# A change to a kernel

A Trainium2 kernel in Tile. Each change is traced through the code before it is run; then its result is given, and at the end why.

## The reference

~~~python
import numpy as np
def setup_inputs():
    num_nodes, num_edges, dim = 4096, 65536, 128
    src = np.random.randint(0, num_nodes, size=num_edges)
    dst = np.random.randint(0, num_nodes, size=num_edges)
    return {
        "node_features": np.random.randn(num_nodes, dim).astype(np.float32),
        "edge_index_src": src.astype(np.int32),
        "edge_index_dst": dst.astype(np.int32),
    }
def reference(node_features: np.ndarray, edge_index_src: np.ndarray,
              edge_index_dst: np.ndarray) -> np.ndarray:
    num_nodes, dim = node_features.shape
    output = np.zeros((num_nodes, dim), dtype=np.float32)
    for i in range(len(edge_index_src)):
        output[edge_index_dst[i]] += node_features[edge_index_src[i]]
    return output
import numpy as _np_drawn
_drawn = setup_inputs
def setup_inputs():
    _np_drawn.random.seed(219964988)
    return _drawn()
~~~

## The kernel

This version passes the check below.

~~~python
from contextlib import ExitStack
import concourse.bass as bass
import concourse.tile as tile
from concourse import bass_utils, mybir
from concourse._compat import with_exitstack
from concourse.masks import make_identity, make_lower_triangular
P = 128
F32 = mybir.dt.float32
BF16 = mybir.dt.bfloat16
I32 = mybir.dt.int32
U16 = mybir.dt.uint16
OP = mybir.AluOpType
AX = mybir.AxisListType
NB = 32
NCH = 24
NJ = 22
NQ = NCH // 4
GD = 8
CODE0 = 0x2000
@with_exitstack
def kernel_body(
    ctx: ExitStack,
    tc: tile.TileContext,
    node_features: bass.AP,
    edge_index_src: bass.AP,
    edge_index_dst: bass.AP,
    out: bass.AP,
):
    nc = tc.nc
    N, D = node_features.shape
    E = edge_index_src.shape[0]
    T = E // P
    src32 = edge_index_src.tensor.reshape([E]).bitcast(I32)
    dst32 = edge_index_dst.tensor.reshape([E]).bitcast(I32)
    cst = ctx.enter_context(tc.tile_pool(name="cst", bufs=1))
    flagp = ctx.enter_context(tc.tile_pool(name="flagp", bufs=1))
    fmax = flagp.tile([P, 8], F32, name="fmax")
    flag_i = flagp.tile([1, 1], I32, name="flag_i")
    ident = cst.tile([P, P], F32, name="ident")
    make_identity(nc, ident[:])
    with ExitStack() as fast:
        fast.enter_context(tc.manual_schedule())
        _fast(fast, tc, node_features, src32, dst32, out, cst, ident, fmax, flag_i, T)
    over = nc.values_load(flag_i[0:1, 0:1], min_val=0, max_val=1)
    with tc.If(over > 0):
        _general(tc, node_features, edge_index_src, edge_index_dst, out, ident)
def _fast(ctx, tc, X, src32, dst32, out, cst, ident, fmax, flag_i, T):
    nc = tc.nc
    V, S, G, PE = nc.vector, nc.scalar, nc.gpsimd, nc.tensor
    sb1 = ctx.enter_context(tc.tile_pool(name="sb1", bufs=1))
    sb2 = ctx.enter_context(tc.tile_pool(name="sb2", bufs=2))
    ps = ctx.enter_context(tc.tile_pool(name="ps", bufs=2, space=bass.MemoryType.PSUM))
    NT = NCH * NJ
    raw = sb1.tile([P, 7 * NT], I32, name="raw", tag="cum")
    rawd = raw[:, :2 * NT].rearrange("p (t w) -> p t w", w=2)
    raws = raw[:, 2 * NT:4 * NT].rearrange("p (t w) -> p t w", w=2)
    blk_i = raw[:, 4 * NT:5 * NT]
    code_i = raw[:, 5 * NT:6 * NT]
    sblk_i = raw[:, 6 * NT:]
    nc.sync.dma_start(out=rawd[:, :T, :], in_=bass.AP(dst32, 0, [[2 * T, P], [2, T], [1, 2]]))
    nc.scalar.dma_start(out=raws[:, :T, :], in_=bass.AP(src32, 0, [[2 * T, P], [2, T], [1, 2]]))
    V.memset(rawd[:, T:, :], 4096)
    V.memset(raws[:, T:, :], 0)
    identb = cst.tile([P, P], BF16, name="identb")
    V.tensor_copy(out=identb[:], in_=ident[:])
    before = cst.tile([P, P], BF16, name="before")
    G.memset(before[:], 1.0)
    G.affine_select(out=before[:], in_=before[:], pattern=[[1, P]], base=0,
                    channel_multiplier=-1, compare_op=OP.is_gt, fill=0.0)
    iota = cst.tile([P, P], U16, name="iota")
    G.iota(iota[:], pattern=[[1, P]], base=0, channel_multiplier=0)
    x3 = cst.tile([P, NB, 3, P], BF16, name="x3")
    d_lo = rawd[:, :, 0]
    s_lo = raws[:, :, 0]
    kd = sb1.tile([P, NCH * NJ], BF16, name="kd")
    kb = sb1.tile([P, NQ, NJ, 4], BF16, name="kb")
    ka = sb1.tile([P, NQ, NJ, 4], U16, name="ka")
    V.tensor_single_scalar(out=blk_i, in_=d_lo, scalar=7, op=OP.logical_shift_right)
    V.tensor_copy(out=kd[:], in_=blk_i)
    V.tensor_scalar(out=code_i, in0=s_lo, scalar1=127, scalar2=7,
                    op0=OP.bitwise_and, op1=OP.logical_shift_left)
    V.scalar_tensor_tensor(out=code_i, in0=d_lo, scalar=127, in1=code_i,
                           op0=OP.bitwise_and, op1=OP.bitwise_or)
    V.tensor_single_scalar(out=sblk_i, in_=s_lo, scalar=7, op=OP.logical_shift_right)
    def by_quad(t):
        return t.rearrange("p (j q l) -> p q j l", q=NQ, l=4)
    S.activation(out=kb[:], in_=by_quad(sblk_i), func=mybir.ActivationFunctionType.Copy, bias=1.0)
    S.activation(out=ka[:], in_=by_quad(code_i), func=mybir.ActivationFunctionType.Copy,
                 bias=float(CODE0))
    kab = ka[:].bitcast(BF16)
    JQ = NJ * NQ
    oh1 = sb1.tile([P, JQ, NB, 4], BF16, name="oh1", tag="oh")
    kdv = kd[:].rearrange("p (m l) -> p m l", l=4)
    psb = [ps.tile([P, 1024], F32, name=f"psb{h}", tag="psA") for h in range(2)]
    for b in range(NB):
        V.tensor_single_scalar(out=oh1[:, :, b, :], in_=kdv, scalar=float(b), op=OP.is_equal)
    for h in range(2):
        for j in range(NJ):
            PE.matmul(out=psb[h][:, :384], lhsT=before[:],
                      rhs=oh1[:, j * NQ:(j + 1) * NQ, 16 * h:16 * h + 16, :],
                      start=j == 0, stop=j == NJ - 1)
    v1 = {}
    def spread1(q):
        v1[q] = sb2.tile([P, NJ, 2, NB, 4], BF16, name="v1", tag="t1")
        ohq = oh1[:].rearrange("p (j q) b l -> p q j b l", q=NQ)[:, q]
        for k, key in ((0, kab), (1, kb[:])):
            V.tensor_tensor(out=v1[q][:, :, k], in0=ohq,
                            in1=key[:, q, :, None, :].to_broadcast([P, NJ, NB, 4]), op=OP.mult)
    spread1(0)
    cum1 = sb1.tile([P, NJ, NQ, NB, 4], BF16, name="cum1", tag="cum")
    oh1j = oh1[:].rearrange("p (j q) b l -> p j (q b l)", q=NQ)
    cum1j = cum1[:].rearrange("p j q b l -> p j (q b l)")
    for h in range(2):
        S.copy(out=cum1[:, 0, :, 16 * h:16 * h + 16, :],
               in_=psb[h][:, :384].rearrange("p (q b l) -> p q b l", q=NQ, b=16))
    for j in range(1, NJ):
        V.tensor_tensor(out=cum1j[:, j], in0=cum1j[:, j - 1], in1=oh1j[:, j - 1], op=OP.add)
    HJ = NJ // 2
    rank1 = sb1.tile([P, NQ, NJ, 4, 2], BF16, name="rank1")
    for h in range(2):
        js = slice(h * HJ, (h + 1) * HJ)
        V.tensor_tensor(out=cum1j[:, js], in0=cum1j[:, js], in1=oh1j[:, js], op=OP.mult)
        psr = ps.tile([P, 512], F32, name="psr", tag="misc")
        for b in range(NB):
            PE.matmul(out=psr[:, :HJ * NCH], lhsT=identb[:],
                      rhs=cum1[:, js, :, b, :].rearrange("p j q l -> p (j q) l"),
                      start=b == 0, stop=b == NB - 1)
        for k in range(2):
            S.copy(out=rank1[:, :, js, :, k],
                   in_=psr[:, :HJ * NCH].rearrange("p (j q l) -> p q j l", q=NQ, l=4))
    spread1(1)
    V.tensor_reduce(out=fmax[:, 0:1], in_=rank1[:].rearrange("p q j l k -> p (q j l k)"),
                    op=OP.max, axis=AX.X)
    sa = sb1.tile([P, NCH, NB], BF16, name="sa")
    sbk = sb1.tile([P, NCH, NB], BF16, name="sbk")
    def onehot(dst, keys2, n):
        V.tensor_tensor(
            out=dst.rearrange("p i (m k) -> p i m k", k=2),
            in0=iota[:, None, :].to_broadcast([P, n, P]).rearrange("p i (m k) -> p i m k", k=2),
            in1=keys2[:, :, None, :].to_broadcast([P, n, P // 2, 2]), op=OP.is_equal)
    for q in range(NQ):
        if q > 1:
            spread1(q)
        p1 = sb2.tile([P, NJ * 4, P], BF16, name="p1", tag="t2")
        onehot(p1[:], rank1[:, q].rearrange("p j l k -> p (j l) k"), NJ * 4)
        psm = ps.tile([P, 512], F32, name="psm", tag="misc")
        for l in range(4):
            js = [j for j in range(NJ) if j * NCH + q * 4 + l < T]
            for j in js:
                PE.matmul(out=psm[:, l * 64:(l + 1) * 64], lhsT=p1[:, j * 4 + l, :],
                          rhs=v1[q][:, j, :, :, l].rearrange("p k b -> p (k b)"),
                          start=j == js[0], stop=j == js[-1])
        pv = psm[:, :256].rearrange("p (l k b) -> p l k b", l=4, k=2)
        S.copy(out=sa[:, q * 4:q * 4 + 4, :], in_=pv[:, :, 0, :])
        S.copy(out=sbk[:, q * 4:q * 4 + 4, :], in_=pv[:, :, 1, :])
    for i in range(0, NB, 8):
        xf = sb2.tile([P, 8, P], F32, name="xf")
        nc.sync.dma_start(out=xf[:], in_=X[i * P:(i + 8) * P, :].rearrange("(s p) f -> p s f", p=P))
        for v in range(3):
            S.copy(out=x3[:, i:i + 8, v, :], in_=xf[:])
            if v < 2:
                V.tensor_tensor(out=xf[:], in0=xf[:], in1=x3[:, i:i + 8, v, :], op=OP.subtract)
    state = {}
    def pass2(g):
        d0 = g * GD
        ov2 = sb1.tile([P, 2, NCH, NB, GD], BF16, name="ov2", tag="oh")
        oh2, v2 = ov2[:, 0], ov2[:, 1]
        for s in range(NB):
            V.tensor_single_scalar(out=oh2[:, :, s, :], in_=sbk[:, :, d0:d0 + GD],
                                   scalar=float(s + 1), op=OP.is_equal)
        psb2 = ps.tile([P, 512], F32, name="psb2", tag="misc")
        for c in range(NCH):
            PE.matmul(out=psb2[:, :NB * GD], lhsT=before[:], rhs=oh2[:, c],
                      start=c == 0, stop=c == NCH - 1)
        cum2 = sb1.tile([P, NCH, NB, GD], BF16, name="cum2", tag="cum")
        S.copy(out=cum2[:, 0], in_=psb2[:, :NB * GD].rearrange("p (s d) -> p s d", s=NB))
        yield
        V.tensor_tensor(out=v2, in0=oh2,
                        in1=sa[:, :, None, d0:d0 + GD].to_broadcast([P, NCH, NB, GD]), op=OP.mult)
        yield
        for c in range(1, NCH):
            V.tensor_tensor(out=cum2[:, c], in0=cum2[:, c - 1], in1=oh2[:, c - 1], op=OP.add)
        V.tensor_tensor(out=cum2[:], in0=cum2[:], in1=oh2, op=OP.mult)
        psr = ps.tile([P, 512], F32, name="psr2", tag="misc")
        for s in range(NB):
            PE.matmul(out=psr[:, :NCH * GD], lhsT=identb[:], rhs=cum2[:, :, s, :],
                      start=s == 0, stop=s == NB - 1)
        rank2 = sb2.tile([P, GD, NCH, 2], BF16, name="rank2")
        for k in range(2):
            S.copy(out=rank2[:, :, :, k],
                   in_=psr[:, :NCH * GD].rearrange("p (c d) -> p d c", d=GD))
        yield
        V.tensor_reduce(out=fmax[:, 1 + g:2 + g], in_=rank2[:].rearrange("p d c k -> p (d c k)"),
                        op=OP.max, axis=AX.X)
        ps2 = None
        pa = sb2.tile([P, GD, NB], BF16, name="pa")
        slo2 = sb2.tile([P, GD, NB, 2], U16, name="slo2")
        dlo2 = sb2.tile([P, GD, NB, 2], U16, name="dlo2")
        for half in range(2):
            ps2 = ps.tile([P, 512], F32, name="ps2", tag="misc")
            for d in range(half * 4, half * 4 + 4):
                p2 = sb2.tile([P, NCH, P], BF16, name="p2")
                onehot(p2[:], rank2[:, d], NCH)
                for c in range(NCH):
                    PE.matmul(out=ps2[:, (d % 4) * NB:(d % 4 + 1) * NB], lhsT=p2[:, c, :],
                              rhs=v2[:, c, :, d], start=c == 0, stop=c == NCH - 1)
            hs = slice(half * 4, half * 4 + 4)
            S.copy(out=pa[:, hs], in_=ps2[:, :4 * NB].rearrange("p (d s) -> p d s", d=4))
            if half == 0:
                yield
        pau = pa[:].bitcast(U16).rearrange("p d s -> p (d s)")[:, :, None].to_broadcast(
            [P, GD * NB, 2])
        V.tensor_scalar(out=slo2[:].rearrange("p d s k -> p (d s) k"), in0=pau, scalar1=7,
                        scalar2=None, op0=OP.logical_shift_right)
        V.tensor_single_scalar(out=dlo2[:].rearrange("p d s k -> p (d s) k"), in_=pau,
                               scalar=127, op=OP.bitwise_and)
        state[g] = (slo2, dlo2)
        yield
    iotas = cst.tile([P, P], U16, name="iotas")
    G.iota(iotas[:], pattern=[[1, P]], base=CODE0 >> 7, channel_multiplier=0)
    def onehots(d):
        g, dd = divmod(d, GD)
        slo2, dlo2 = state[g]
        oh = sb2.tile([P, 2, NB, P], BF16, name="oh", tag="t2")
        ohs, ohd = oh[:, 0], oh[:, 1]
        for dst, io, keys in ((ohs, iotas, slo2), (ohd, iota, dlo2)):
            V.tensor_tensor(
                out=dst.rearrange("p i (m k) -> p i m k", k=2),
                in0=io[:, None, :].to_broadcast([P, NB, P]).rearrange("p i (m k) -> p i m k", k=2),
                in1=keys[:, dd, :, None, :].to_broadcast([P, NB, P // 2, 2]), op=OP.is_equal)
        return ohs, ohd
    def blocks(k, oh, a):
        psa = ps.tile([P, 1024], F32, name="psa", tag="psA")
        for i in range(8):
            s = k * 8 + i
            PE.matmul(out=psa[:, i * P:(i + 1) * P], lhsT=oh[0][:, s, :], rhs=oh[1][:, s, :],
                      start=True, stop=True)
        S.copy(out=a[:, k * 8:k * 8 + 8, :], in_=psa[:].rearrange("p (s m) -> p s m", s=8))
    def product(k, a, pso):
        for s in range(k * 8, k * 8 + 8):
            for v in range(3):
                PE.matmul(out=pso[:, :P], lhsT=a[:, s, :], rhs=x3[:, s, v, :],
                          start=s == 0 and v == 0, stop=s == NB - 1 and v == 2)
    def finish(d, pso):
        res = sb2.tile([P, P], F32, name="res")
        S.copy(out=res[:], in_=pso[:, :P])
        nc.sync.dma_start(out=out[d * P:(d + 1) * P, :], in_=res[:])
    for _ in pass2(0):
        pass
    gen = None
    prev = None
    for d in range(NB):
        if d % GD == 0:
            for _ in gen or ():
                pass
            gen = pass2(d // GD + 1) if d // GD + 1 < NB // GD else None
        oh = onehots(d)
        if gen is not None:
            next(gen, None)
        a = sb2.tile([P, NB, P], BF16, name="a", tag="t1")
        pso = ps.tile([P, 512], F32, name="pso", tag="pso")
        for k in range(4):
            blocks(k, oh, a)
            if prev is not None:
                product(k, prev[1], prev[2])
        if prev is not None:
            finish(prev[0], prev[2])
        prev = (d, a, pso)
    for k in range(4):
        product(k, prev[1], prev[2])
    finish(prev[0], prev[2])
    fall = cst.tile([P, 1], F32, name="fall")
    V.tensor_reduce(out=fall[:], in_=fmax[:, :1 + NB // GD], op=OP.max, axis=AX.X)
    psf = ps.tile([P, 512], F32, name="psf", tag="misc")
    PE.transpose(out=psf[:1, :P], in_=fall[:], identity=ident[:])
    fone = cst.tile([1, 1], F32, name="fone")
    V.tensor_reduce(out=fone[:], in_=psf[:1, :P], op=OP.max, axis=AX.X)
    V.tensor_single_scalar(out=flag_i[:], in_=fone[:], scalar=127.5, op=OP.is_gt)
def _general(tc, X, edge_src, edge_dst, out, ident):
    nc = tc.nc
    N, D = X.shape
    E = edge_src.shape[0]
    with ExitStack() as ctx:
        sb = ctx.enter_context(tc.tile_pool(name="gsb", bufs=1))
        ps = ctx.enter_context(tc.tile_pool(name="gps", bufs=1, space=bass.MemoryType.PSUM))
        strictL = sb.tile([P, P], F32, name="strictL")
        make_lower_triangular(nc, strictL[:], val=1.0, diag=False)
        zt = sb.tile([P, D], F32, name="zt")
        nc.vector.memset(zt[:], 0.0)
        for i in range(N // P):
            nc.gpsimd.dma_start(out=out[i * P:(i + 1) * P, :], in_=zt[:])
        idx = []
        for name, e in (("src", edge_src), ("dst", edge_dst)):
            h = e.tensor.reshape([E]).bitcast(I32)
            idx.append(bass.AP(h, 0, [[2 * P, E // P], [2, P], [1, 1]]))
        with tc.For_i(0, E // P, 1) as j:
            src_col = sb.tile([P, 1], I32, name="src_col")
            dst_col = sb.tile([P, 1], I32, name="dst_col")
            nc.gpsimd.dma_start(out=src_col[:], in_=idx[0][bass.ds(j, 1)].rearrange("o p w -> (o p) w"))
            nc.gpsimd.dma_start(out=dst_col[:], in_=idx[1][bass.ds(j, 1)].rearrange("o p w -> (o p) w"))
            rows = sb.tile([P, D], F32, name="rows")
            nc.gpsimd.indirect_dma_start(
                out=rows[:], out_offset=None, in_=X[:, :],
                in_offset=bass.IndirectOffsetOnAxis(ap=src_col[:, :1], axis=0))
            dst_f = sb.tile([P, 1], F32, name="dst_f")
            nc.vector.tensor_copy(out=dst_f[:], in_=dst_col[:])
            dst_t = ps.tile([P, P], F32, name="dst_t")
            nc.tensor.transpose(out=dst_t[:], in_=dst_f[:].to_broadcast([P, P]), identity=ident[:])
            dst_row = sb.tile([P, P], F32, name="dst_row")
            nc.vector.tensor_copy(out=dst_row[:], in_=dst_t[:])
            same = sb.tile([P, P], F32, name="same")
            nc.vector.tensor_tensor(out=same[:], in0=dst_f[:].to_broadcast([P, P]),
                                    in1=dst_row[:], op=OP.is_equal)
            earlier = sb.tile([P, P], F32, name="earlier")
            nc.vector.tensor_tensor(out=earlier[:], in0=same[:], in1=strictL[:], op=OP.mult)
            cnt = sb.tile([P, 1], F32, name="cnt")
            nc.vector.tensor_reduce(out=cnt[:], in_=earlier[:], op=OP.add, axis=AX.X)
            first = sb.tile([P, 1], F32, name="first")
            nc.vector.tensor_single_scalar(out=first[:], in_=cnt[:], scalar=0.0, op=OP.is_equal)
            sums = ps.tile([P, D], F32, name="sums")
            nc.tensor.matmul(out=sums[:], lhsT=same[:], rhs=rows[:], start=True, stop=True)
            m = sb.tile([P, D], F32, name="m")
            nc.vector.tensor_copy(out=m[:], in_=sums[:])
            use_f = sb.tile([P, 1], F32, name="use_f")
            nc.vector.tensor_scalar(out=use_f[:], in0=dst_f[:], scalar1=float(-N), scalar2=None,
                                    op0=OP.add)
            nc.vector.tensor_scalar(out=use_f[:], in0=use_f[:], scalar1=first[:, :1],
                                    scalar2=float(N), op0=OP.mult, op1=OP.add)
            use = sb.tile([P, 1], I32, name="use")
            nc.vector.tensor_copy(out=use[:], in_=use_f[:])
            nc.gpsimd.indirect_dma_start(
                out=out[:, :], out_offset=bass.IndirectOffsetOnAxis(ap=use[:, :1], axis=0),
                in_=m[:], in_offset=None, compute_op=OP.add, bounds_check=N - 1,
                oob_is_err=False)
_INS = ['node_features', 'edge_index_src', 'edge_index_dst']
_OUTS = [((4096, 128), 'float32')]
def kernel(**inputs):
    import numpy as _np
    import concourse.bacc as _bacc
    import concourse.tile as _tile
    from concourse import mybir as _mybir
    from concourse.bass_utils import run_bass_kernel_spmd as _run
    nc = _bacc.Bacc("TRN2", target_bir_lowering=False, num_devices=1)
    arrays, args = {}, []
    for name in _INS:
        a = _np.ascontiguousarray(inputs[name])
        if a.dtype.kind in "iu":
            a = a.astype(_np.int64)
        arrays[f"in_{name}_dram"] = a
        args.append(nc.dram_tensor(f"in_{name}_dram", a.shape, _mybir.dt.from_np(a.dtype), kind="ExternalInput").ap())
    for i, (shape, dtype) in enumerate(_OUTS):
        dt = _mybir.dt.from_np(_np.dtype(dtype))
        args.append(nc.dram_tensor(f"out_{i}_dram", shape, dt, kind="ExternalOutput").ap())
    with _tile.TileContext(nc) as tc:
        kernel_body(tc, *args)
    r = _run(nc, [arrays], core_ids=[0])
    got = tuple(r.results[0][f"out_{i}_dram"] for i in range(len(_OUTS)))
    return got[0]
~~~

## The check

Each version is built for the chip and then run in the instruction-level simulator with its race detector on. The run must end, and the outputs must be finite and agree with the reference within bounds. A version can fail by a data race, a semaphore race, a deadlock, NaN or inf, wrong values, a read of memory that it has not written, or a refusal by the build. The simulator fills memory that was never written with NaN and refuses most reads of bytes that still belong to an earlier tile. Tile gives a tile its slot at its first write; tiles of one tag take their slots in the order in which the code first writes them, while other ready work may be reordered; a deadlock over slots is found when the kernel is built.

## Change 1, to the kernel above

~~~diff
--- before.py
+++ after.py
@@ -14,9 +14,13 @@
 NB = 32
 NCH = 24
 NJ = 22
+NH = NCH // 2
 NQ = NCH // 4
-GD = 8
+QH = NQ // 2
 CODE0 = 0x2000
+KG = 10
+GROUPS = (6, 8, 8)
+GE = 2
 @with_exitstack
 def kernel_body(
     ctx: ExitStack,
@@ -34,24 +38,28 @@
     dst32 = edge_index_dst.tensor.reshape([E]).bitcast(I32)
     cst = ctx.enter_context(tc.tile_pool(name="cst", bufs=1))
     flagp = ctx.enter_context(tc.tile_pool(name="flagp", bufs=1))
+    dram = ctx.enter_context(tc.tile_pool(name="dram", bufs=1, space=bass.MemoryType.DRAM))
     fmax = flagp.tile([P, 8], F32, name="fmax")
     flag_i = flagp.tile([1, 1], I32, name="flag_i")
+    x3d = dram.tile([N, 3 * P], BF16, name="x3d")
     ident = cst.tile([P, P], F32, name="ident")
     make_identity(nc, ident[:])
     with ExitStack() as fast:
         fast.enter_context(tc.manual_schedule())
-        _fast(fast, tc, node_features, src32, dst32, out, cst, ident, fmax, flag_i, T)
+        _fast(fast, tc, node_features, src32, dst32, out, ident, fmax, flag_i, x3d, T)
     over = nc.values_load(flag_i[0:1, 0:1], min_val=0, max_val=1)
     with tc.If(over > 0):
         _general(tc, node_features, edge_index_src, edge_index_dst, out, ident)
-def _fast(ctx, tc, X, src32, dst32, out, cst, ident, fmax, flag_i, T):
+def _fast(ctx, tc, X, src32, dst32, out, ident, fmax, flag_i, x3d, T):
     nc = tc.nc
     V, S, G, PE = nc.vector, nc.scalar, nc.gpsimd, nc.tensor
+    COPY = mybir.ActivationFunctionType.Copy
     sb1 = ctx.enter_context(tc.tile_pool(name="sb1", bufs=1))
     sb2 = ctx.enter_context(tc.tile_pool(name="sb2", bufs=2))
+    xg = ctx.enter_context(tc.tile_pool(name="xg", bufs=6))
     ps = ctx.enter_context(tc.tile_pool(name="ps", bufs=2, space=bass.MemoryType.PSUM))
     NT = NCH * NJ
-    raw = sb1.tile([P, 7 * NT], I32, name="raw", tag="cum")
+    raw = sb1.tile([P, 7 * NT], I32, name="raw", tag="c1")
     rawd = raw[:, :2 * NT].rearrange("p (t w) -> p t w", w=2)
     raws = raw[:, 2 * NT:4 * NT].rearrange("p (t w) -> p t w", w=2)
     blk_i = raw[:, 4 * NT:5 * NT]
@@ -61,22 +69,50 @@
     nc.scalar.dma_start(out=raws[:, :T, :], in_=bass.AP(src32, 0, [[2 * T, P], [2, T], [1, 2]]))
     V.memset(rawd[:, T:, :], 4096)
     V.memset(raws[:, T:, :], 0)
-    identb = cst.tile([P, P], BF16, name="identb")
+    NX = 4
+    BX = NB // NX
+    xf = []
+    for i in range(NX):
+        xf.append(xg.tile([P, BX, P], F32, name="xf", tag="xg"))
+        nc.sync.dma_start(out=xf[i][:], in_=X[i * BX * P:(i + 1) * BX * P, :].rearrange(
+            "(s p) f -> p s f", p=P))
+    identb = sb1.tile([P, P], BF16, name="identb")
+    before = sb1.tile([P, P], BF16, name="before")
+    ones = sb1.tile([P, P], BF16, name="ones")
+    upto = sb1.tile([P, P], BF16, name="upto")
+    iota = sb1.tile([P, P], U16, name="iota")
+    iotas = sb1.tile([P, P], U16, name="iotas")
     V.tensor_copy(out=identb[:], in_=ident[:])
-    before = cst.tile([P, P], BF16, name="before")
-    G.memset(before[:], 1.0)
-    G.affine_select(out=before[:], in_=before[:], pattern=[[1, P]], base=0,
+    G.memset(ones[:], 1.0)
+    G.affine_select(out=before[:], in_=ones[:], pattern=[[1, P]], base=0,
                     channel_multiplier=-1, compare_op=OP.is_gt, fill=0.0)
-    iota = cst.tile([P, P], U16, name="iota")
+    G.affine_select(out=upto[:], in_=ones[:], pattern=[[-1, P]], base=0,
+                    channel_multiplier=1, compare_op=OP.is_ge, fill=0.0)
     G.iota(iota[:], pattern=[[1, P]], base=0, channel_multiplier=0)
-    x3 = cst.tile([P, NB, 3, P], BF16, name="x3")
+    G.iota(iotas[:], pattern=[[1, P]], base=CODE0 >> 7, channel_multiplier=0)
+    p2b = [sb1.tile([P, NCH, P], BF16, name=f"p2b{i}") for i in range(2)]
+    for t in p2b:
+        G.memset(t[:, :NH, 64:], 0.0)
+        G.memset(t[:, NH:, :64], 0.0)
     d_lo = rawd[:, :, 0]
     s_lo = raws[:, :, 0]
-    kd = sb1.tile([P, NCH * NJ], BF16, name="kd")
+    kdh = [sb1.tile([P, NJ, NH], BF16, name=f"kd{h}") for h in range(2)]
     kb = sb1.tile([P, NQ, NJ, 4], BF16, name="kb")
     ka = sb1.tile([P, NQ, NJ, 4], U16, name="ka")
     V.tensor_single_scalar(out=blk_i, in_=d_lo, scalar=7, op=OP.logical_shift_right)
-    V.tensor_copy(out=kd[:], in_=blk_i)
+    for h in range(2):
+        V.tensor_copy(out=kdh[h][:], in_=blk_i.rearrange("p (j c) -> p j c", c=NCH)[
+            :, :, h * NH:(h + 1) * NH])
+    oh1 = [sb1.tile([P, NJ, QH, NB, 4], BF16, name=f"oh1{h}", tag=f"o{h}") for h in range(2)]
+    cum1 = [None, None]
+    def oh1s(h):
+        for b in range(NB):
+            V.tensor_single_scalar(
+                out=oh1[h][:].rearrange("p j q b l -> p (j q) b l")[:, :, b, :],
+                in_=kdh[h][:].rearrange("p j (q l) -> p (j q) l", l=4),
+                scalar=float(b), op=OP.is_equal)
+    oh1s(0)
+    oh1s(1)
     V.tensor_scalar(out=code_i, in0=s_lo, scalar1=127, scalar2=7,
                     op0=OP.bitwise_and, op1=OP.logical_shift_left)
     V.scalar_tensor_tensor(out=code_i, in0=d_lo, scalar=127, in1=code_i,
@@ -84,151 +120,231 @@
     V.tensor_single_scalar(out=sblk_i, in_=s_lo, scalar=7, op=OP.logical_shift_right)
     def by_quad(t):
         return t.rearrange("p (j q l) -> p q j l", q=NQ, l=4)
-    S.activation(out=kb[:], in_=by_quad(sblk_i), func=mybir.ActivationFunctionType.Copy, bias=1.0)
-    S.activation(out=ka[:], in_=by_quad(code_i), func=mybir.ActivationFunctionType.Copy,
-                 bias=float(CODE0))
+    x3 = sb1.tile([P, NB, 3, P], BF16, name="x3")
+    def x_part(i, v):
+        S.copy(out=x3[:, i * BX:(i + 1) * BX, v, :], in_=xf[i][:])
+        if v < 2:
+            G.tensor_tensor(out=xf[i][:], in0=xf[i][:], in1=x3[:, i * BX:(i + 1) * BX, v, :],
+                            op=OP.subtract)
+        else:
+            nc.sync.dma_start(
+                out=x3d[i * BX * P:(i + 1) * BX * P, :].rearrange("(s p) w -> p s w", p=P),
+                in_=x3[:, i * BX:(i + 1) * BX, :, :].rearrange("p s v f -> p s (v f)"))
+    for i in range(NX):
+        x_part(i, 0)
+    later = {(0, 3): (0, 1), (0, 7): (1, 1), (0, 11): (2, 1), (0, 15): (3, 1),
+             (0, 19): (0, 2), (1, 1): (1, 2), (1, 5): (2, 2), (1, 9): (3, 2)}
+    def counts(h):
+        cum1[h] = sb1.tile([P, NJ, QH, NB, 4], BF16, name=f"cum1{h}", tag=f"c{h}")
+        flat = [t[h][:].rearrange("p j q b l -> p j (q b l)") for t in (cum1, oh1)]
+        for j in range(NJ):
+            if j % 2 == 0:
+                psc = ps.tile([P, 1024], F32, name="psc", tag="psA")
+            o = psc[:, (j % 2) * 512:(j % 2) * 512 + 384]
+            todo = [(before, flat[1][:, j])]
+            if j >= 1:
+                todo.append((ones, flat[1][:, j - 1]))
+            if j >= 2:
+                todo += [(upto, flat[1][:, j - 2]), (identb, flat[0][:, j - 2])]
+            for i, (w, rhs) in enumerate(todo):
+                PE.matmul(out=o, lhsT=w[:], rhs=rhs, start=i == 0, stop=i == len(todo) - 1)
+            S.copy(out=flat[0][:, j], in_=o)
+            if (h, j) == (0, 0):
+                S.activation(out=kb[:], in_=by_quad(sblk_i), func=COPY, bias=1.0)
+                S.activation(out=ka[:], in_=by_quad(code_i), func=COPY, bias=float(CODE0))
+            if (h, j) in later:
+                x_part(*later[h, j])
+    counts(0)
     kab = ka[:].bitcast(BF16)
-    JQ = NJ * NQ
-    oh1 = sb1.tile([P, JQ, NB, 4], BF16, name="oh1", tag="oh")
-    kdv = kd[:].rearrange("p (m l) -> p m l", l=4)
-    psb = [ps.tile([P, 1024], F32, name=f"psb{h}", tag="psA") for h in range(2)]
-    for b in range(NB):
-        V.tensor_single_scalar(out=oh1[:, :, b, :], in_=kdv, scalar=float(b), op=OP.is_equal)
-    for h in range(2):
-        for j in range(NJ):
-            PE.matmul(out=psb[h][:, :384], lhsT=before[:],
-                      rhs=oh1[:, j * NQ:(j + 1) * NQ, 16 * h:16 * h + 16, :],
-                      start=j == 0, stop=j == NJ - 1)
     v1 = {}
     def spread1(q):
         v1[q] = sb2.tile([P, NJ, 2, NB, 4], BF16, name="v1", tag="t1")
-        ohq = oh1[:].rearrange("p (j q) b l -> p q j b l", q=NQ)[:, q]
         for k, key in ((0, kab), (1, kb[:])):
-            V.tensor_tensor(out=v1[q][:, :, k], in0=ohq,
+            V.tensor_tensor(out=v1[q][:, :, k], in0=oh1[q // QH][:, :, q % QH],
                             in1=key[:, q, :, None, :].to_broadcast([P, NJ, NB, 4]), op=OP.mult)
-    spread1(0)
-    cum1 = sb1.tile([P, NJ, NQ, NB, 4], BF16, name="cum1", tag="cum")
-    oh1j = oh1[:].rearrange("p (j q) b l -> p j (q b l)", q=NQ)
-    cum1j = cum1[:].rearrange("p j q b l -> p j (q b l)")
-    for h in range(2):
-        S.copy(out=cum1[:, 0, :, 16 * h:16 * h + 16, :],
-               in_=psb[h][:, :384].rearrange("p (q b l) -> p q b l", q=NQ, b=16))
-    for j in range(1, NJ):
-        V.tensor_tensor(out=cum1j[:, j], in0=cum1j[:, j - 1], in1=oh1j[:, j - 1], op=OP.add)
+    rank1 = [sb1.tile([P, QH, 4, NJ, 2], BF16, name=f"rank1{h}") for h in range(2)]
     HJ = NJ // 2
-    rank1 = sb1.tile([P, NQ, NJ, 4, 2], BF16, name="rank1")
-    for h in range(2):
-        js = slice(h * HJ, (h + 1) * HJ)
-        V.tensor_tensor(out=cum1j[:, js], in0=cum1j[:, js], in1=oh1j[:, js], op=OP.mult)
-        psr = ps.tile([P, 512], F32, name="psr", tag="misc")
-        for b in range(NB):
-            PE.matmul(out=psr[:, :HJ * NCH], lhsT=identb[:],
-                      rhs=cum1[:, js, :, b, :].rearrange("p j q l -> p (j q) l"),
-                      start=b == 0, stop=b == NB - 1)
-        for k in range(2):
-            S.copy(out=rank1[:, :, js, :, k],
-                   in_=psr[:, :HJ * NCH].rearrange("p (j q l) -> p q j l", q=NQ, l=4))
-    spread1(1)
-    V.tensor_reduce(out=fmax[:, 0:1], in_=rank1[:].rearrange("p q j l k -> p (q j l k)"),
-                    op=OP.max, axis=AX.X)
+    def ranks(h):
+        for i in range(2):
+            js = slice(i * HJ, (i + 1) * HJ)
+            V.tensor_tensor(out=cum1[h][:, js], in0=cum1[h][:, js], in1=oh1[h][:, js], op=OP.mult)
+            psr = ps.tile([P, 512], F32, name="psr", tag="misc")
+            for b in range(NB):
+                PE.matmul(out=psr[:, :HJ * NH], lhsT=identb[:],
+                          rhs=cum1[h][:, js, :, b, :].rearrange("p j q l -> p (j q) l"),
+                          start=b == 0, stop=b == NB - 1)
+            for k in range(2):
+                S.copy(out=rank1[h][:, :, :, js, k],
+                       in_=psr[:, :HJ * NH].rearrange("p (j q l) -> p q l j", q=QH, l=4))
     sa = sb1.tile([P, NCH, NB], BF16, name="sa")
     sbk = sb1.tile([P, NCH, NB], BF16, name="sbk")
-    def onehot(dst, keys2, n):
+    def onehot(dst, keys2, n, m=P, io=None):
+        io = (io or iota)[:, None, :m].to_broadcast([P, n, m])
         V.tensor_tensor(
             out=dst.rearrange("p i (m k) -> p i m k", k=2),
-            in0=iota[:, None, :].to_broadcast([P, n, P]).rearrange("p i (m k) -> p i m k", k=2),
-            in1=keys2[:, :, None, :].to_broadcast([P, n, P // 2, 2]), op=OP.is_equal)
-    for q in range(NQ):
-        if q > 1:
-            spread1(q)
-        p1 = sb2.tile([P, NJ * 4, P], BF16, name="p1", tag="t2")
-        onehot(p1[:], rank1[:, q].rearrange("p j l k -> p (j l) k"), NJ * 4)
+            in0=io.rearrange("p i (m k) -> p i m k", k=2),
+            in1=keys2[:, :, None, :].to_broadcast([P, n, m // 2, 2]), op=OP.is_equal)
+    def move1(q):
         psm = ps.tile([P, 512], F32, name="psm", tag="misc")
         for l in range(4):
+            if l % 2 == 0:
+                p1 = sb2.tile([P, 2, NJ, P], BF16, name="p1", tag="t2")
+            onehot(p1[:, l % 2], rank1[q // QH][:, q % QH, l], NJ)
             js = [j for j in range(NJ) if j * NCH + q * 4 + l < T]
             for j in js:
-                PE.matmul(out=psm[:, l * 64:(l + 1) * 64], lhsT=p1[:, j * 4 + l, :],
+                PE.matmul(out=psm[:, l * 64:(l + 1) * 64], lhsT=p1[:, l % 2, j, :],
                           rhs=v1[q][:, j, :, :, l].rearrange("p k b -> p (k b)"),
                           start=j == js[0], stop=j == js[-1])
         pv = psm[:, :256].rearrange("p (l k b) -> p l k b", l=4, k=2)
         S.copy(out=sa[:, q * 4:q * 4 + 4, :], in_=pv[:, :, 0, :])
         S.copy(out=sbk[:, q * 4:q * 4 + 4, :], in_=pv[:, :, 1, :])
-    for i in range(0, NB, 8):
-        xf = sb2.tile([P, 8, P], F32, name="xf")
-        nc.sync.dma_start(out=xf[:], in_=X[i * P:(i + 8) * P, :].rearrange("(s p) f -> p s f", p=P))
-        for v in range(3):
-            S.copy(out=x3[:, i:i + 8, v, :], in_=xf[:])
-            if v < 2:
-                V.tensor_tensor(out=xf[:], in0=xf[:], in1=x3[:, i:i + 8, v, :], op=OP.subtract)
-    state = {}
+    gidx = sb1.tile([P, NCH, KG], I32, name="gidx")
+    gkey = sb1.tile([P, NCH, KG, 2], U16, name="gkey")
+    gt1 = sb1.tile([P, 4, KG], I32, name="gt1")
+    gt2 = sb1.tile([P, 4, KG], U16, name="gt2")
+    gt3 = sb1.tile([P, 4, KG], F32, name="gt3")
+    def gather_keys(q):
+        cs = slice(q * 4, q * 4 + 4)
+        code = sa[:, cs, :KG].bitcast(U16)
+        V.tensor_single_scalar(out=gt2[:], in_=code, scalar=7, op=OP.logical_shift_right)
+        V.tensor_copy(out=gt1[:], in_=gt2[:])
+        V.scalar_tensor_tensor(out=gt3[:], in0=sbk[:, cs, :KG], scalar=128.0, in1=gt1[:],
+                               op0=OP.mult, op1=OP.add)
+        V.tensor_scalar(out=gidx[:, cs, :], in0=gt3[:], scalar1=-float(P + (CODE0 >> 7)),
+                        scalar2=0.0, op0=OP.add, op1=OP.max)
+        V.tensor_scalar(out=gt3[:], in0=sbk[:, cs, :KG], scalar1=0.5, scalar2=128.0,
+                        op0=OP.is_lt, op1=OP.mult)
+        V.tensor_single_scalar(out=gt2[:], in_=code, scalar=127, op=OP.bitwise_and)
+        for k in range(2):
+            V.tensor_tensor(out=gkey[:, cs, :, k], in0=gt3[:], in1=gt2[:], op=OP.add)
+    rows = {}
+    def gather(d, q):
+        t = xg.tile([P, 4, 3 * P], BF16, name="rows", tag="xg")
+        for l in range(4):
+            G.indirect_dma_start(
+                out=t[:, l, :], out_offset=None, in_=x3d[:, :],
+                in_offset=bass.IndirectOffsetOnAxis(ap=gidx[:, q * 4 + l, d:d + 1], axis=0))
+        rows[d, q] = t
+    psg = {}
+    def gather_sum(d, q):
+        oh = sb2.tile([P, 4, P], BF16, name="ohg", bufs=6)
+        onehot(oh[:], gkey[:, q * 4:q * 4 + 4, d, :], 4)
+        if q == 0:
+            psg[d] = ps.tile([P, 512], F32, name="psg", tag=f"pso{d % 2 if d < GE else 1}", bufs=1)
+        t = rows.pop((d, q))
+        for l in range(4):
+            PE.matmul(out=psg[d][:, :3 * P], lhsT=oh[:, l, :], rhs=t[:, l, :],
+                      start=q == 0 and l == 0, stop=q == NQ - 1 and l == 3)
+        if q == NQ - 1:
+            finish(d, psg.pop(d))
+    def finish(d, pso):
+        res = sb2.tile([P, P], F32, name="res")
+        V.tensor_reduce(out=res[:], in_=pso[:, :3 * P].rearrange("p (v f) -> p f v", v=3),
+                        op=OP.add, axis=AX.X)
+        nc.sync.dma_start(out=out[d * P:(d + 1) * P, :], in_=res[:])
+    order = [(d, q) for q in range(NQ) for d in range(GE)]
+    order += [(d, q) for d in range(GE, KG) for q in range(NQ)]
+    issued, summed, ready = 0, 0, 0
+    def issue(n):
+        nonlocal issued
+        while issued < min(n, len(order)):
+            gather(*order[issued])
+            issued += 1
+    def add_up(n):
+        nonlocal summed
+        while summed < min(n, len(order)):
+            issue(min(summed + 6, ready))
+            gather_sum(*order[summed])
+            summed += 1
+    spread1(0)
+    ranks(0)
+    counts(1)
+    for q in range(NQ):
+        if q == QH:
+            ranks(1)
+        move1(q)
+        if q + 1 < NQ:
+            spread1(q + 1)
+        else:
+            for h in range(2):
+                V.tensor_reduce(out=fmax[:, h:h + 1],
+                                in_=rank1[h][:].rearrange("p q l j k -> p (q l j k)"),
+                                op=OP.max, axis=AX.X)
+        gather_keys(q)
+        ready = GE * (q + 1)
+        issue(min(summed + 6, ready))
+        if q >= 1:
+            add_up(GE * q)
+    first = [KG + sum(GROUPS[:g]) for g in range(len(GROUPS))]
+    keys2 = {}
     def pass2(g):
-        d0 = g * GD
-        ov2 = sb1.tile([P, 2, NCH, NB, GD], BF16, name="ov2", tag="oh")
-        oh2, v2 = ov2[:, 0], ov2[:, 1]
+        d0, gd = first[g], GROUPS[g]
+        oh2 = sb1.tile([P, NCH, NB, gd], BF16, name="oh2", tag="o0")
+        v2 = sb1.tile([P, NCH, NB, gd], BF16, name="v2", tag="o1")
         for s in range(NB):
-            V.tensor_single_scalar(out=oh2[:, :, s, :], in_=sbk[:, :, d0:d0 + GD],
+            V.tensor_single_scalar(out=oh2[:, :, s, :], in_=sbk[:, :, d0:d0 + gd],
                                    scalar=float(s + 1), op=OP.is_equal)
-        psb2 = ps.tile([P, 512], F32, name="psb2", tag="misc")
-        for c in range(NCH):
-            PE.matmul(out=psb2[:, :NB * GD], lhsT=before[:], rhs=oh2[:, c],
-                      start=c == 0, stop=c == NCH - 1)
-        cum2 = sb1.tile([P, NCH, NB, GD], BF16, name="cum2", tag="cum")
-        S.copy(out=cum2[:, 0], in_=psb2[:, :NB * GD].rearrange("p (s d) -> p s d", s=NB))
-        yield
-        V.tensor_tensor(out=v2, in0=oh2,
-                        in1=sa[:, :, None, d0:d0 + GD].to_broadcast([P, NCH, NB, GD]), op=OP.mult)
-        yield
-        for c in range(1, NCH):
-            V.tensor_tensor(out=cum2[:, c], in0=cum2[:, c - 1], in1=oh2[:, c - 1], op=OP.add)
-        V.tensor_tensor(out=cum2[:], in0=cum2[:], in1=oh2, op=OP.mult)
+        yield
+        W = NB * gd
+        psb = ps.tile([P, 512], F32, name="psb", tag="misc")
+        for h in range(2):
+            for c in range(NH):
+                PE.matmul(out=psb[:, h * W:(h + 1) * W], lhsT=before[:], rhs=oh2[:, h * NH + c],
+                          start=c == 0, stop=c == NH - 1)
+        cum2 = sb1.tile([P, NCH, NB, gd], BF16, name="cum2", tag="c0")
+        for h in range(2):
+            S.copy(out=cum2[:, h * NH],
+                   in_=psb[:, h * W:(h + 1) * W].rearrange("p (s d) -> p s d", s=NB))
+        V.tensor_tensor(out=v2[:], in0=oh2[:],
+                        in1=sa[:, :, None, d0:d0 + gd].to_broadcast([P, NCH, NB, gd]), op=OP.mult)
+        yield
+        cums = cum2[:].rearrange("p (h c) s d -> p h c s d", h=2)
+        ohs2 = oh2[:].rearrange("p (h c) s d -> p h c s d", h=2)
+        for c in range(1, NH):
+            V.tensor_tensor(out=cums[:, :, c], in0=cums[:, :, c - 1], in1=ohs2[:, :, c - 1],
+                            op=OP.add)
+        yield
+        V.tensor_tensor(out=cum2[:], in0=cum2[:], in1=oh2[:], op=OP.mult)
+        yield
         psr = ps.tile([P, 512], F32, name="psr2", tag="misc")
         for s in range(NB):
-            PE.matmul(out=psr[:, :NCH * GD], lhsT=identb[:], rhs=cum2[:, :, s, :],
+            PE.matmul(out=psr[:, :NCH * gd], lhsT=identb[:], rhs=cum2[:, :, s, :],
                       start=s == 0, stop=s == NB - 1)
-        rank2 = sb2.tile([P, GD, NCH, 2], BF16, name="rank2")
+        rank2 = sb2.tile([P, gd, NCH, 2], BF16, name="rank2")
         for k in range(2):
             S.copy(out=rank2[:, :, :, k],
-                   in_=psr[:, :NCH * GD].rearrange("p (c d) -> p d c", d=GD))
-        yield
-        V.tensor_reduce(out=fmax[:, 1 + g:2 + g], in_=rank2[:].rearrange("p d c k -> p (d c k)"),
+                   in_=psr[:, :NCH * gd].rearrange("p (c d) -> p d c", d=gd))
+        ps2 = ps.tile([P, 512], F32, name="ps2", tag="misc")
+        for d in range(gd):
+            p2 = p2b[d % 2]
+            for h in range(2):
+                cs = slice(h * NH, (h + 1) * NH)
+                onehot(p2[:, cs, h * 64:h * 64 + 64], rank2[:, d, cs], NH, 64)
+            for c in range(NCH):
+                PE.matmul(out=ps2[:, d * NB:(d + 1) * NB], lhsT=p2[:, c, :],
+                          rhs=v2[:, c, :, d], start=c == 0, stop=c == NCH - 1)
+            if d % 3 == 2 and d < gd - 1:
+                yield
+        V.tensor_reduce(out=fmax[:, 2 + g:3 + g], in_=rank2[:].rearrange("p d c k -> p (d c k)"),
                         op=OP.max, axis=AX.X)
-        ps2 = None
-        pa = sb2.tile([P, GD, NB], BF16, name="pa")
-        slo2 = sb2.tile([P, GD, NB, 2], U16, name="slo2")
-        dlo2 = sb2.tile([P, GD, NB, 2], U16, name="dlo2")
-        for half in range(2):
-            ps2 = ps.tile([P, 512], F32, name="ps2", tag="misc")
-            for d in range(half * 4, half * 4 + 4):
-                p2 = sb2.tile([P, NCH, P], BF16, name="p2")
-                onehot(p2[:], rank2[:, d], NCH)
-                for c in range(NCH):
-                    PE.matmul(out=ps2[:, (d % 4) * NB:(d % 4 + 1) * NB], lhsT=p2[:, c, :],
-                              rhs=v2[:, c, :, d], start=c == 0, stop=c == NCH - 1)
-            hs = slice(half * 4, half * 4 + 4)
-            S.copy(out=pa[:, hs], in_=ps2[:, :4 * NB].rearrange("p (d s) -> p d s", d=4))
-            if half == 0:
-                yield
+        yield
+        pa = sb2.tile([P, gd, NB], BF16, name="pa")
+        S.copy(out=pa[:], in_=ps2[:, :W].rearrange("p (d s) -> p d s", d=gd))
         pau = pa[:].bitcast(U16).rearrange("p d s -> p (d s)")[:, :, None].to_broadcast(
-            [P, GD * NB, 2])
+            [P, W, 2])
+        slo2 = sb2.tile([P, gd, NB, 2], U16, name="slo2")
+        dlo2 = sb2.tile([P, gd, NB, 2], U16, name="dlo2")
         V.tensor_scalar(out=slo2[:].rearrange("p d s k -> p (d s) k"), in0=pau, scalar1=7,
                         scalar2=None, op0=OP.logical_shift_right)
         V.tensor_single_scalar(out=dlo2[:].rearrange("p d s k -> p (d s) k"), in_=pau,
                                scalar=127, op=OP.bitwise_and)
-        state[g] = (slo2, dlo2)
-        yield
-    iotas = cst.tile([P, P], U16, name="iotas")
-    G.iota(iotas[:], pattern=[[1, P]], base=CODE0 >> 7, channel_multiplier=0)
-    def onehots(d):
-        g, dd = divmod(d, GD)
-        slo2, dlo2 = state[g]
+        keys2[g] = (slo2, dlo2)
+        yield
+    def onehots(g, i):
         oh = sb2.tile([P, 2, NB, P], BF16, name="oh", tag="t2")
-        ohs, ohd = oh[:, 0], oh[:, 1]
-        for dst, io, keys in ((ohs, iotas, slo2), (ohd, iota, dlo2)):
-            V.tensor_tensor(
-                out=dst.rearrange("p i (m k) -> p i m k", k=2),
-                in0=io[:, None, :].to_broadcast([P, NB, P]).rearrange("p i (m k) -> p i m k", k=2),
-                in1=keys[:, dd, :, None, :].to_broadcast([P, NB, P // 2, 2]), op=OP.is_equal)
-        return ohs, ohd
+        for k, io in ((0, iotas), (1, iota)):
+            onehot(oh[:, k], keys2[g][k][:, i], NB, io=io)
+        return oh[:, 0], oh[:, 1]
     def blocks(k, oh, a):
         psa = ps.tile([P, 1024], F32, name="psa", tag="psA")
         for i in range(8):
@@ -238,44 +354,48 @@
         S.copy(out=a[:, k * 8:k * 8 + 8, :], in_=psa[:].rearrange("p (s m) -> p s m", s=8))
     def product(k, a, pso):
         for s in range(k * 8, k * 8 + 8):
-            for v in range(3):
-                PE.matmul(out=pso[:, :P], lhsT=a[:, s, :], rhs=x3[:, s, v, :],
-                          start=s == 0 and v == 0, stop=s == NB - 1 and v == 2)
-    def finish(d, pso):
-        res = sb2.tile([P, P], F32, name="res")
-        S.copy(out=res[:], in_=pso[:, :P])
-        nc.sync.dma_start(out=out[d * P:(d + 1) * P, :], in_=res[:])
-    for _ in pass2(0):
-        pass
-    gen = None
+            PE.matmul(out=pso[:, :3 * P], lhsT=a[:, s, :],
+                      rhs=x3[:, s, :, :].rearrange("p v f -> p (v f)"),
+                      start=s == 0, stop=s == NB - 1)
+    STEPS = 8
+    ready = len(order)
+    for i, _ in enumerate(pass2(0)):
+        add_up(GE * NQ + i // 2)
+    n0 = summed
     prev = None
-    for d in range(NB):
-        if d % GD == 0:
-            for _ in gen or ():
-                pass
-            gen = pass2(d // GD + 1) if d // GD + 1 < NB // GD else None
-        oh = onehots(d)
-        if gen is not None:
-            next(gen, None)
-        a = sb2.tile([P, NB, P], BF16, name="a", tag="t1")
-        pso = ps.tile([P, 512], F32, name="pso", tag="pso")
-        for k in range(4):
-            blocks(k, oh, a)
-            if prev is not None:
-                product(k, prev[1], prev[2])
-        if prev is not None:
-            finish(prev[0], prev[2])
-        prev = (d, a, pso)
+    slot, slots = 0, sum(GROUPS)
+    for g, gd in enumerate(GROUPS):
+        gen = pass2(g + 1) if g + 1 < len(GROUPS) else iter(())
+        done = 0
+        for i in range(gd):
+            oh = onehots(g, i)
+            while done < -(-STEPS * (i + 1) // gd):
+                next(gen, None)
+                done += 1
+            a = sb2.tile([P, NB, P], BF16, name="a", tag="t1")
+            pso = ps.tile([P, 512], F32, name="pso", tag="pso0", bufs=1)
+            for k in range(4):
+                blocks(k, oh, a)
+                if prev is not None:
+                    product(k, prev[1], prev[2])
+                if prev is not None and k == 3:
+                    finish(prev[0], prev[2])
+            slot += 1
+            add_up(n0 + (len(order) - n0) * slot // slots)
+            prev = (first[g] + i, a, pso)
+        for _ in gen:
+            pass
     for k in range(4):
         product(k, prev[1], prev[2])
     finish(prev[0], prev[2])
-    fall = cst.tile([P, 1], F32, name="fall")
-    V.tensor_reduce(out=fall[:], in_=fmax[:, :1 + NB // GD], op=OP.max, axis=AX.X)
+    V.tensor_single_scalar(out=fmax[:, :2], in_=fmax[:, :2], scalar=-64.0, op=OP.add)
+    fall = sb1.tile([P, 1], F32, name="fall")
+    V.tensor_reduce(out=fall[:], in_=fmax[:, :2 + len(GROUPS)], op=OP.max, axis=AX.X)
     psf = ps.tile([P, 512], F32, name="psf", tag="misc")
     PE.transpose(out=psf[:1, :P], in_=fall[:], identity=ident[:])
-    fone = cst.tile([1, 1], F32, name="fone")
+    fone = sb1.tile([1, 1], F32, name="fone")
     V.tensor_reduce(out=fone[:], in_=psf[:1, :P], op=OP.max, axis=AX.X)
-    V.tensor_single_scalar(out=flag_i[:], in_=fone[:], scalar=127.5, op=OP.is_gt)
+    V.tensor_single_scalar(out=flag_i[:], in_=fone[:], scalar=63.5, op=OP.is_gt)
 def _general(tc, X, edge_src, edge_dst, out, ident):
     nc = tc.nc
     N, D = X.shape
~~~

### Trace

1. The diff in order.
 - Constants: `NH`=12, `QH`=3, `KG`=10, `GROUPS`=(6,8,8), `GE`=2.
 - `x3d`: a DRAM tile of 4096 x 384 bf16. Pool `xg` has 6 slots shared by `xf` and `rows`.
 - `raw` moves to tag c1. There are early X loads, masks `ones` and `upto`, and buffers `p2b` zeroed in halves.
 - `oh1`, `cum1`, `kd` and `rank1` are split by h. Tags are o0, o1, c0, c1.
 - `counts` moves the prefix sum to PE. `x_part` is spread through it.
 - `move1` takes two l per `p1`. `gather_keys`, `gather` and `gather_sum` handle destination blocks 0 to 9.
 - `pass2` handles blocks 10 to 31 with ranks below 64 per half. `product` is 384 wide, and `finish` reduces over v.
 - PSUM tags become pso0 and pso1 with one buffer each. The flag becomes 63.5 after subtracting 64 from `fmax[:, :2]`.

2. SBUF bytes per partition.
 - sb1: c0, c1, o0, o1 are 16896 each = 67584. Six masks and iotas 1536. `p2b` 12288. `kd` 1088 padded. `kb` and `ka` 2112. `x3` 24576. `rank1` 2112. `sa` and `sbk` 3072. `gidx` and `gkey` 1920. `gt` tiles 416. `fall` and `fone` 64. Sum 116768.
 - `xg`: 6 x 4096 = 24576.
 - sb2: t1 2 x 11264, t2 2 x 16384, `ohg` 6 x 1024, `res` 1024, `rank2` 1536, `pa` 1024, `slo2` and `dlo2` 4096. Sum 69120.
 - `ident` and flags 576. Total 211040. The Trainium skill's SBUF page leaves about 208 KiB, so about 1,800 bytes remain. It fits, narrowly.

3. PSUM: psA 2 x 2 banks, misc 2, pso0 1, pso1 1, making 8 of 8. `psc` halves start at 0 and 512 fp32, one bank each, 384 wide. `psb` is 2 x 256 = 512 at gd=8. `ps2` is 256. `pso` and `psg` are 384. All stay in a bank.

4. Does a second `start` destroy an earlier group? In `psm`, `psb`, `ps2` and `psa`, groups share a bank but run one after another. The Trainium skill's PSUM page says `first_mm` clears bits and not data, and a closed group needs only its data. `psg[0]` and `psg[1]` interleave over q, but lie in pso0 and pso1, separate banks.

5. Is the new prefix right? `before` keeps k<m. `upto` has value k-m and keeps >=0, its exact complement. j=0: before·oh0. j=1: adds ones·oh0. j=2: before·oh2 + ones·oh1 + upto·oh0 + cum0, where cum0 = before·oh0, giving ones·oh0. At j=21, `cum[19]` carries the same invariant. The order changes to (j, p), but ranks stay unique per chunk and block. Counts near 88 are exact in bf16. Padding has block 32 and matches no b, so its value in `v1` is zero.

6. Layouts. `kdh` has j stride 12 and q stride 4, so (j q) merges. The `cum1` slice has j stride 384 and q stride 128, and merges too. `psr` uses 11 x 12 = 132 columns, and the copy to `rank1` permutes (j q l) into q l j. `rank1[...][:, q % QH, l]` is [P,22,2], as `onehot` wants with n=22. `p1[:, l % 2]` is written before its matmuls.

7. Slots of tags c and o. `cum1[1]` takes c1 from `raw`. The last readers of `raw` are the `kb` and `ka` activations at (0,0) of `counts(0)`, emitted earlier. `oh2` takes o0 after `spread1(2)` and `ranks(0)`. `v2` takes o1 after `spread1(5)` and `ranks(1)`. `cum2` takes c0 after `ranks(0)`. No cycle.

8. X parts. `later` gives (0..3,1), then (0,2) in `counts(0)` at 19, and (1,2), (2,2), (3,2) in `counts(1)` at 1, 5, 9. Each v=2 issues the store to `x3d`; all four precede the first `gather`, which follows `move1(0)`. The GpSimd subtract has all operands in SBUF. The residual split equals the old one. DRAM row s*128+p holds (v f), matching the 384 columns gathered. The store is on sync and the gather on GpSimd. Does anything order them? `x3d` is a tile, so its accesses carry generated waits.

9. Gather indices. Code>>7 is slo+64; `sbk`*128 is (sblk+1)*128; adding -(128+64) gives sblk*128+slo, in 0..4095. An empty slot gives -192, clamped to 0, and key 128+0, which no iota value 0..127 equals. It fetches row 0, finite, times zero. Nonempty `sbk` is at least 1, so `is_lt` 0.5 gives zero. fp32 holds all values exactly.

10. Does the window exceed six `xg` slots? At q=0 `ready`=2 and two gathers issue. At q=1 `ready`=4, four issue, then `add_up(2)`. At q=5 `ready`=12 and `add_up(10)`. Always issued <= summed+6, so a seventh tile waits only on a sum emitted earlier. `xf` tiles are finished by then.

11. pso tags. `add_up(12)` at i=0 of `pass2(0)` finishes d=0 and d=1. Later d>=2 reuse pso1 in sequence. Main `pso` has one buffer while `prev` is pending: can two be live? Iteration i calls `tile()`, but its tile is first written by `product` in iteration i+1, after `finish` of the former. The slot comes at first write, so there is no deadlock. The last step calls `add_up(60)` at slot 22 of 22, and order has 12+48 = 60.

12. `pass2`. Blocks start at 10, 16, 24 and end at 32. `psb` half h sums before·oh2 over 12 chunks, and the chain over c adds in-half counts, giving unique ranks per half and s. The mean is 32 with deviation 5.7, so 64 is over five deviations off. `p2` columns 64: are zero for c<12 and :64 for c>=12, from the memsets, and only the complements are rewritten. `p2b[d % 2]` reuse is a tracked write after read. An empty slot has `v2` zero.

13. Generator steps. gd=8 yields four, then after d=2 and 5, then two: eight, equal to `STEPS`. With gd=6 the host loop reaches -(-8*6//6)=8. `keys2[g+1]` is set before its `onehots`. `ps2` stays in misc across yields, but no other misc tile is written between. `slo2` with two slots covers group g while g+1 is made.

14. Product and end. `a` is [slo, dlo], rhs is `x3` for s as (v f), and `finish` sums v on VectorE from one PSUM input, which is legal. `fmax` columns 0..4 are all written. Pass-1 rank >127.5 becomes >63.5 after -64. A raised flag still leads to `_general`, which rewrites `out`.

15. `(io or iota)` tests a tile's truth; the printed lines do not show a `__len__`, and an ordinary object is true. The indirect source `x3d[:, :]` is a whole tile. Its acceptance by the builder is not shown, but the form is that of `X[:, :]`.

16. Weighing. No fault was found. The riskiest new access is the indirect read of `x3d`, closed by the four stores emitted in `counts` ahead of `gather` and by indices clamped and derived within 0..4095. The tightest resources are PSUM, with 8 of 8 banks taken, and SBUF, with about 1,800 bytes spare. The forecast is a pass.

Verdict before the run: it passes the check (chance of passing: 85 in 100).

### Result

The version passed the check.

## Why change 1 passed

A near version read memory that it had not written, or went out of bounds:

~~~text
RuntimeError: Attempt to read data for sbuf tensor gidx_334 (id: 34) accessed memory that's uninitialized
~~~

From that version to this one:

~~~diff
--- before.py
+++ after.py
@@ -245,5 +245,5 @@
     order = [(d, q) for q in range(NQ) for d in range(GE)]
     order += [(d, q) for d in range(GE, KG) for q in range(NQ)]
-    issued, summed = 0, 0
+    issued, summed, ready = 0, 0, 0
     def issue(n):
         nonlocal issued
@@ -254,5 +254,5 @@
         nonlocal summed
         while summed < min(n, len(order)):
-            issue(summed + 6)
+            issue(min(summed + 6, ready))
             gather_sum(*order[summed])
             summed += 1
@@ -272,7 +272,6 @@
                                 op=OP.max, axis=AX.X)
         gather_keys(q)
-        for d in range(GE):
-            if issued < 6:
-                issue(issued + 1)
+        ready = GE * (q + 1)
+        issue(min(summed + 6, ready))
         if q >= 1:
             add_up(GE * q)
@@ -360,4 +359,5 @@
                       start=s == 0, stop=s == NB - 1)
     STEPS = 8
+    ready = len(order)
     for i, _ in enumerate(pass2(0)):
         add_up(GE * NQ + i // 2)
~~~

The easiest place to break is the look-ahead of the gathers. `gather(d, q)` reads `gidx[:, q * 4 + l, d:d + 1]`, and only `gather_keys(q)` writes those chunk columns. `gidx` is filled quad by quad while gathers are already being issued, so program order has to put each write first. A wait can only follow a write already emitted.

The near version called `issue(summed + 6)` inside `add_up`. By hand, at q=1 four gathers were out: (0,0), (1,0), (0,1), (1,1). Then `add_up(2)` with `summed` 0 called `issue(6)` and emitted (0,2) and (1,2). Those read `gidx` chunks 8 to 11, which `gather_keys(2)` had not yet written. The message names `gidx_334` as uninitialized. It does not name the instruction, so this pair is the likely one.

In this version `ready = GE * (q + 1)` and `issue(min(summed + 6, ready))` cap the gathers at 4 for q=1 and 12 for q=5. The six-slot window still holds. `ready = len(order)` lifts the cap only after the loop, when all six quads are written. The sums never outrun the cap either, since `add_up(GE * q)` asks for at most 10 of 12. The deciding rule, no read of bytes never written, comes from the check and the message.

The trace in hindsight. The forecast was right, but the real risk was only half closed. Step 10 ran the deciding numbers ("At q=1 `ready`=4, four issue, then `add_up(2)`") and asked only about the six `xg` slots, never whether `gidx` was written for each gathered quad. Step 9 checked the values of the indices, not when they are written, and step 16 named the `x3d` read as riskiest without that order.

Recounted: 211040 bytes with about 1,800 spare, 60 gathers in `order`, eight yields at gd=8.

Step 15 rested on a guess about the truth value in `(io or iota)` and on the builder accepting `x3d[:, :]` as an indirect source; the pass settles both for this build and simulator. On the chip, not run.

To carry over. When a change issues gathers ahead of their sums while the index tile is still being filled in parts, check for each trip that the look-ahead is capped by the parts already written as well as by the free slots.
